# A change to a kernel

A Trainium2 kernel in raw Bass. Each change is traced through the code before it is run; then its result is given, and at the end why.

## The inputs

From the reference program:

~~~python
D_MODEL = 1024
BATCH = 1
SEQ = 512
DEPTH = 1
CTX_LEN = 256
GRID_W = 64
N_MIXERS = 2
EPS = 1e-6
N_MOD = 6
HG_EXPAND = 128
HG_HEADS = D_MODEL // HG_EXPAND
HG_DV = D_MODEL // HG_HEADS
HG_CHUNK = 64
N_HG_PROJ = 5
POOL_WINDOWS = (2, 4, 8, 16)
POOL_GROUPS = len(POOL_WINDOWS)
POOL_GDIM = D_MODEL // POOL_GROUPS
N_EXPERTS = 16
N_EXPERT_GROUPS = 4
EXPERTS_PER_GROUP = N_EXPERTS // N_EXPERT_GROUPS
TOP_K = 2
D_EXPERT = 256
DEPTH_2 = 2
CHUNK = 64
N_CONV_LAYERS = (DEPTH_2 + 1) // 2
N_GDN_LAYERS = DEPTH_2 // 2
CONV_WIDTH = 3
GDN_HEADS = 8
GDN_HEAD_DIM = D_MODEL // GDN_HEADS
GDN_QK_DIM = GDN_HEADS * GDN_HEAD_DIM
GDN_V_DIM = GDN_HEADS * GDN_HEAD_DIM
GDN_CONV_WIDTH = 4
GDN_IN_DIM = 2 * GDN_QK_DIM + 2 * GDN_V_DIM + 2 * GDN_HEADS
N_GROUPS = 8
EXPERTS_PER_GROUP_2 = 8
N_EXPERTS_2 = N_GROUPS * EXPERTS_PER_GROUP_2
D_EXPERT_2 = D_MODEL // 4
D_SHARED = D_MODEL // 2
MOE_BLOCK = 128
NORM_EPS = 1e-6
_drawn_inputs = setup_inputs
def setup_inputs(seed=0):
    out = dict(first_inputs(seed))
    for name, value in second_inputs(seed + 1).items():
        if name != "x":
            out[name + "_2"] = value
    return out
def setup_inputs(seed=0):
    import zlib
    import numpy as np
    out = dict(_drawn_inputs(seed))
    spreads = {}
    factors = {'ctx': 27.267,
     'c_ctx': 6.793,
     'hg_lb_bwd': 2.975,
     'gdn_norm_w_2': 14.11,
     'moe_group_b_2': 5.052,
     'moe_expert_b_2': 5.57,
     'hg_lb_fwd': 4.157}
    for name, (base, spread) in spreads.items():
        noise = np.random.default_rng([zlib.crc32(name.encode()), seed]).standard_normal(out[name].shape)
        drawn = base * np.exp(spread * noise) if base else spread * noise
        out[name] = __import__('jax').numpy.asarray(drawn.astype(out[name].dtype))
    for name, factor in factors.items():
        out[name] = (out[name] * factor).astype(out[name].dtype)
    return out
~~~

## The kernel

This version passes the check below. Parts that the changes do not touch are left out, as marked.

~~~python
F = 1024
NTOK = 512
NCTX = 256
EPS = 1e-6
class Dry:
    def __getattr__(self, name):
        return lambda *a, **k: self
    def __enter__(self):
        return self
    def __exit__(self, *a):
        return False
    def __gt__(self, other):
        return self
class Line:
    def __init__(self, name, sem, marks):
        self.name, self.sem, self.marks = name, sem, marks
    def begin(self, e):
        self.e, self.n, self.passed = e, 0, {}
    def mark(self, *label):
        self.n += 1
        if label:
            self.marks[label] = (self.sem, self.n)
        return self.sem, 1
    def here(self):
        return (self.sem, self.n)
    def end(self, name):
        self.marks["end", name, self.name] = self.here()
    def wait_ge(self, *marks):
        for m in marks:
            if m is not None and m[1] > self.passed.get(m[0], 0):
                self.e.wait_ge(m[0], m[1])
                self.passed[m[0]] = m[1]
# ... lines 33 to 39 left out
        self.sem, self.marks, self.n = sem, marks, 0
    def next(self, *label):
        self.n += 1
        if label:
            self.marks[label] = (self.sem, 16 * self.n)
        return self.sem, 16
# ... lines 46 to 52 left out
        self.which, self.held, self.n = list(which), held, 0
    def take(self, done):
        i = self.which[self.n % len(self.which)]
        self.n += 1
        before, self.held[i] = self.held.get(i), done
        return i, before
def program(nc, I, out):
# ... lines 60 to 65 left out
    i32 = mybir.dt.int32
# ... lines 67 to 73 left out
    def sem(name):
        return ctx.enter_context(nc.semaphore(name))
# ... lines 76 to 82 stand in the diff
                pass
    ring = sb("ring", [128, RINGN * 2048])
    ar = sb("arena", [128, 32256])
# ... lines 86 to 92 left out
    iota = sb("iota", [128, 128])
# ... lines 94 to 96 left out
    tile128 = sb("tile128", [128, 4])
# ... lines 98 to 107 left out
    def view(off, *shape):
        n = 1
        for s in shape:
            n *= s
        v = ar[:, off:off + n]
        if len(shape) == 1:
            return v
        names = "abcd"[:len(shape)]
        return v.rearrange(f"p ({' '.join(names)}) -> p {' '.join(names)}", **dict(zip(names, shape)))
    def part(off):
        return second[AR0 + off][:, :].rearrange("p (k n) -> p k n", k=8)
    def bc(a, *shape):
        return a.to_broadcast([a.shape[0], *shape])
    marks, bank_of, slot_of, pair_of = {}, {}, {}, {}
    state = {}
# ... lines 123 to 129 stand in the diff
    d_comb = [sem(f"d_comb{i}") for i in range(8)]
    d_over = [[sem(f"d_over{j}_{i}") for i in range(n)] for j, n in enumerate((7, 8, 8))]
    def at(*label):
        m = marks.get(label)
        if m is None and not state["dry"]:
            raise KeyError(label)
        return m
# ... lines 137 to 146 left out
    def banks(*which):
        return Turn(which, state["banks"])
    def slots(*which):
        return Turn(which, state["slots"])
    def meet(line, name):
        line.wait_ge(*(at("end", name, o) for o in ("pe", "ve", "ac", "gp") if o != line.name), line.here())
    def bank(*label):
        return PS[:, bank_of.get(label, 0), :]
    def take(turn, *label, done=None):
        bank_of[label], before = turn.take(done or ("ev", *label))
        if before:
            P.wait_ge(at(*before))
        return PS[:, bank_of[label], :]
    def mm(o, l, r, st, sp):
        return P.e.matmul(o, l, r, start=st, stop=sp)
# ... lines 162 to 167 left out
    def act(o, i, f, *label, **kw):
        A.wait_ge(A.here())
        A.e.activation(o, i, f, **kw).then_inc(*A.mark(*label))
    def tables():
        A.e.preload_act_table_set("natural_log_exp_and_others")
    def tt(o, a, b, op, *label):
        V.wait_ge(V.here())
        V.e.tensor_tensor(o, a, b, op).then_inc(*V.mark(*label))
    def ts(o, a, s1, s2, op0, op1, *label):
        V.wait_ge(V.here())
        if s2 is None:
            V.e.tensor_scalar(o, a, s1, None, op0).then_inc(*V.mark(*label))
        else:
            V.e.tensor_scalar(o, a, s1, s2, op0, op1).then_inc(*V.mark(*label))
    def stt(o, a, s, b, op0, op1, *label):
        V.wait_ge(V.here())
        V.e.scalar_tensor_tensor(o, a, s, b, op0, op1).then_inc(*V.mark(*label))
# ... lines 185 to 187 left out
    def cp(o, a, *label):
        V.wait_ge(V.here())
        V.e.tensor_copy(o, a).then_inc(*V.mark(*label))
    def recip(o, a, *label):
        V.wait_ge(V.here())
        V.e.reciprocal(o, a).then_inc(*V.mark(*label))
    def gtt(o, a, b, op, *label):
        G.wait_ge(G.here())
        G.e.tensor_tensor(o, a, b, op).then_inc(*G.mark(*label))
    def gcp(o, a, *label):
        G.wait_ge(G.here())
        G.e.tensor_copy(o, a).then_inc(*G.mark(*label))
    def fill(o, v, *label):
        G.wait_ge(G.here())
        G.e.memset(o, v).then_inc(*G.mark(*label))
    def sel(o, i, pattern, base, cm, *label, op=ALU.is_ge, fillv=0.0):
# ... lines 204 to 219 stand in the diff
        load(turn, src, 8, ("lo", *label), *label)
    def pair(*label):
        i = pair_of.get(label, 0)
        return [second[4 * 2048][:, (2 * i + j) * 2048:(2 * i + j + 1) * 2048].rearrange("p (k n) -> p k n", k=8) for j in range(2)]
    def high(done, *label):
        pair_of[label], before = state["pairs"]["turn"].take(done)
        A.wait_ge(at("ld", *label), at(*before) if before else None)
        act(pair(*label)[0], unit(*label), ACT.Copy, "hi", *label)
    def low(*label):
        hi, lo = pair(*label)
        V.wait_ge(at("ld", *label), at("hi", *label))
        tt(lo, unit(*label), hi.bitcast(f32), ALU.subtract, "lo", *label)
    def rsqrt(s, n, *label):
        act(s, s, ACT.Ln, scale=1.0 / n, bias=epsc[:, 0:1])
# ... lines 234 to 252 left out
    for name, src in (("gnorm", I["hg_gnorm"][0]), ("rb", I["router_b"]),
                      ("gb0", I["moe_group_b_2"][0]), ("eb0", I["moe_expert_b_2"][0]),
                      ("gb1", I["moe_group_b_2"][1]), ("eb1", I["moe_expert_b_2"][1]),
                      ("alog", I["gdn_a_log_2"][0]), ("dt", I["gdn_dt_bias_2"][0])):
# ... lines 257 to 270 left out
    xn_d = nc.dram_tensor("xn_d", (NTOK, F), f32, kind="Internal").ap()
# ... lines 272 to 306 left out
        G.e.iota(ioti, pattern=[[1, 128]], base=0, channel_multiplier=0).then_inc(*G.mark())
# ... lines 308 to 317 left out
    MODS = [(I["w_mod"][0], 0, 2, colA[:, BM:BM + 48], m1)]
# ... lines 319 to 323 left out
        which = MODS[n // 24][1]
# ... lines 325 to 342 left out
    def mod_ve(g):
        _, _, nv, bias, dest = MODS[g // 6]
# ... lines 345 to 355 left out
        for j, r, src in STAGED:
            S.e.dma_start(stage[r:r + src.shape[0], j, :], src).then_inc(*D("stage").next("ld", "stage"))
        turn = slots(*range(8))
        for n in range(8):
            mod_sp(n, turn)
        for o, src in ROWS:
            S.e.dma_start(o, src.partition_broadcast(128)).then_inc(*D("rows").next("ld", "rows"))
    def first_pe():
        turn = state["all"] = banks(0, 1, 2, 4, 5, 6, 7)
# ... lines 365 to 420 left out
    h2 = part(17408), part(23552)
# ... lines 422 to 426 left out
        turn = slots(0, 1)
        turn.n = 1
# ... lines 429 to 436 left out
        turn = state["all"]
# ... lines 438 to 488 left out
        act(lt, lt, ACT.Exp, scale=-1.0)
# ... lines 490 to 549 left out
        turn = slots(0, 4)
# ... lines 551 to 564 left out
        hi, lo = h2p[5]
# ... lines 566 to 581 left out
        hi, lo = h2p[7]
# ... lines 583 to 590 left out
        turn = state["body"]
# ... lines 592 to 631 left out
        for _ in proj_pe(0):
# ... lines 633 to 635 left out
        for _ in proj_pe(1):
# ... lines 637 to 663 left out
        label = ("hq", h) if key == "q" else ("h", it)
# ... lines 665 to 732 left out
        for _ in elem_ac(0):
# ... lines 734 to 761 left out
        label = ("hq", h) if key == "q" else ("h", it)
        V.wait_ge(at("ld", "h", key, h), at("hi", *label))
        hi, lo = h2p[slot]
# ... lines 765 to 821 left out
        before = None
# ... lines 823 to 848 left out
        for _ in elem_ve(0):
# ... lines 850 to 924 left out
        hi, lo = pair(name, u)
# ... lines 926 to 963 left out
        turn = slots(0, 1)
# ... lines 965 to 969 left out
        turn = slots(2, 3, 0)
# ... lines 971 to 982 left out
        turn = state["all"]
# ... lines 984 to 1060 left out
    def gate_gp():
# ... lines 1062 to 1064 left out
        G.wait_ge(G.here())
# ... lines 1066 to 1069 left out
        for i, a in enumerate(abm):
            G.e.dma_start(a.rearrange("p (s k) -> p s k", k=8), ab_d[i].rearrange("s (p k) -> p s k", p=128),
                          allow_slow_non_contiguous=True).then_inc(*D("abp").next("ld", "abp"))
    XN, H2T = view(4096, 4, F), view(8192, 8, 512)
    RT0 = 12288
    XG = [view(16384 + 1024 * i, F) for i in range(3)]
    XGT = [view(19456 + 1024 * i, 8, 128) for i in range(2)]
    SG = [view(21504 + 256 * i, 256) for i in range(2)]
# ... lines 1078 to 1083 stand in the diff
    RTY = view(31816, 64)
    FROW = view(27136, F)
    def square(src, c, *label):
        act(DIAG, src, ACT.Square, accum_out=rs[:, c:c + 1])
        rsqrt(rs[:, c:c + 1], F, *label)
    def norm_x(name, t):
        A.wait_ge(at("sq2", name, t))
        act(XN[:, t, :], x[:, t, :], ACT.Copy, "xn", name, t, scale=rs[:, 4 + t:5 + t])
    def norm_mixed_ve(name, t):
        V.wait_ge(at("sq2", name, t))
# ... lines 1094 to 1175 left out
    class Moe:
        def __init__(self, i, before, NE, ab_, weights, shared, gate_col, router):
# ... lines 1178 to 1189 left out
            tmp, NB, NOV = self.tmp, self.NB, self.NOV
# ... lines 1191 to 1199 left out
            if i == 0:
                self.L, self.t1, self.t2 = tmp(4, 16), tmp(16), tmp(16)
            else:
# ... lines 1203 to 1215 stand in the diff
            for s in shape:
                n *= s
            o = view(self.place, *shape)
            self.place += n
            assert self.place <= 14336
            return o
    MO = [Moe(0, "h", 16, abm[0], (I["moe_w_gate"][0], I["moe_w_up"][0], I["moe_w_down"][0]), None, m1[:, 40:48, 0], [I["router_w"]])]
# ... lines 1223 to 1226 left out
    def maybe(line, cond, body, *arrivals):
        n0, passed, a0 = line.n, dict(line.passed), [a.n for a in arrivals]
# ... lines 1229 to 1234 left out
        line.passed = passed
# ... lines 1236 to 1244 left out
    def router_sp(m):
        if m.i:
            S.wait_ge(at("ps", "L", m.i - 1))
        c = 0
        for src in m.router:
# ... lines 1250 to 1261 stand in the diff
                load(turn, m.weights[w][m.G_ * n + h].rearrange("(p k) n -> p k n", p=128), (8, 8, 2)[w], done_with(m, n, w), "m", m.i, n, w, h)
    def done_with(m, n, w):
        return ("ps", "down", m.i, n) if w == 2 else ("ps", "gu", m.i, n, w)
    def moe_load_more(m, turn, n, count):
        ring_ = [state["ring"][i] for i in range(8)]
        for w in range(3):
            for h in range(m.G_):
                j = m.G_ * (n - m.NS) + h
                wt, k = m.weights[w], (8, 8, 2)[w]
                def fetch():
                    src = None
                    if not state["dry"]:
                        e = S.e.value_load(m.eii[0:1, j:j + 1], min_val=0, max_val=m.NE - 1)
                        src = wt[bass.ds(e, 1)].rearrange("a (p k) n -> p (a k) n", p=128)
                    load(turn, src, k, done_with(m, n, w), "m", m.i, n, w, h)
                if h:
# ... lines 1278 to 1329 stand in the diff
        P.wait_ge(at("xg", m.i, n))
        for k in range(8):
            i = tr((ba, bb)[k // 4][:, (k % 4) * 128:(k % 4) * 128 + 128], XG[n % 3][:, k * 128:(k + 1) * 128])
        i.then_inc(*P.mark("ps", "turn", m.i, n))
    def gate_up_pe(m, n):
        turn = state["units"]
        b2 = take(turn, "gu", m.i, n, 0), take(turn, "gu", m.i, n, 1)
        P.wait_ge(at("ev", "ta", m.i, n), at("ev", "tb", m.i, n))
        for w, b in enumerate(b2):
            P.wait_ge(*(at("ld", "m", m.i, n, w, h) for h in range(m.G_)))
# ... lines 1340 to 1343 left out
            i.then_inc(*P.mark("ps", "gu", m.i, n, w))
    def hidden_pe(m, n):
        b = take(state["units"], "hid", m.i, n)
        P.wait_ge(at("ev", "gu", m.i, n, 1))
# ... lines 1348 to 1350 left out
    def down_pe(m, n):
        turn = state["units"]
        b2 = take(turn, "down", m.i, n, 0), take(turn, "down", m.i, n, 1)
        P.wait_ge(at("ev", "hid", m.i, n), *(at("ld", "m", m.i, n, 2, h) for h in range(m.G_)))
        us = [unit("m", m.i, n, 2, h, k=2) for h in range(m.G_)]
        for f, b in enumerate(b2):
            for k in range(2):
# ... lines 1358 to 1377 stand in the diff
                P.wait_ge(at("ld", "sd", m.i, 0), at("ld", "sd", m.i, 1), at("ev", "sh", m.i, 1, 1, 1))
                for k in range(4):
                    i = mm(b, SHA[:, k, t * 128:(t + 1) * 128], unit("sd", m.i, k // 2, k=2)[:, k % 2, n * 512:(n + 1) * 512], k == 0, k == 3)
                i.then_inc(*P.mark("ps", "sd", m.i, t, n))
# ... lines 1382 to 1389 left out
    def prep_ve(m, step):
# ... lines 1391 to 1393 left out
        else:
            b = bank("crow", m.i)
            V.wait_ge(at("ps", "crow", m.i))
            if m.i:
                rows_ = vec[:, m.place_b:m.place_b + 72]
# ... lines 1399 to 1403 left out
    def logits_pe(m, t):
        b = bank("L", m.i)
        P.wait_ge(at("ev", "h2T", m.i, t, 0), at("ev", "h2T", m.i, t, 1), at("wr", m.i))
# ... lines 1407 to 1409 left out
    def positions_pe(m):
# ... lines 1411 to 1415 left out
        mm(o[:, 1:5], onesb[:, :], M[:, 0:4], False, False)
        mm(o[:, 2:5], onesb[:, :], M[:, 0:3], False, False)
# ... lines 1418 to 1424 stand in the diff
        for n in range(8):
# ... lines 1426 to 1433 stand in the diff
            P.wait_ge(at("xn", m.before, t))
            for k in range(8):
                i = tr(b2[k // 4][:, (k % 4) * 128:(k % 4) * 128 + 128], XN[:, t, k * 128:(k + 1) * 128])
                if k % 4 == 3:
                    i.then_inc(*P.mark("ps", "h2T", m.i, t, k // 4))
            if t:
# ... lines 1440 to 1460 stand in the diff
                row_pe(DIAG, "frow", state["side"])
        count = count_of(m, P)
        hidden_pe(m, m.NS - 1)
# ... lines 1464 to 1474 stand in the diff
        V.wait_ge(at("ps", "turn", m.i, n), at("ps", "gu", m.i, n - 2, 1) if n > 1 else None)
        for k in range(4):
            ts(XGT[i][:, k, :], b[:, k * 128:(k + 1) * 128], m.ab[:, k:k + 1], m.ab[:, 8 + k:9 + k], ALU.mult, ALU.add, "ev", "ta", m.i, n)
    def gate_up_ve(m, n):
        V.wait_ge(at("ps", "gu", m.i, n, 1), at("ev", "gu", m.i, n, 0), at("ps", "hid", m.i, n - 2) if n > 1 else None)
        tt(AA[n % 2].rearrange("s (k p) -> s k p", k=2), SG[n % 2].rearrange("s (p k) -> s k p", k=2),
           bank("gu", m.i, n, 1)[:, 0:256].rearrange("s (p k) -> s k p", k=2), ALU.mult, "ev", "gu", m.i, n, 1)
    def hidden_ve(m, n):
# ... lines 1483 to 1503 stand in the diff
            yield
    BIG = 1024.0
    def first_max(a, n, g, oh, mx, cand, mn=None, label=()):
# ... lines 1507 to 1512 left out
    def one_hots(m, n):
        op3 = RTX[:, 0:4 * m.R].bitcast(bf16).rearrange("p (t k) -> p t k", k=m.R)
        oba = RTX[:, 512:512 + 8 * n].rearrange("p (t k) -> p t k", k=n)
        obp, obt = (RTX[:, o:o + 4 * n].bitcast(bf16).rearrange("p (t k) -> p t k", k=n) for o in (768, 896))
        return op3, oba, obp, obt
    f8 = lambda a: a.rearrange("p t n -> p (t n)")
# ... lines 1519 to 1522 left out
        hi = m.hh.bitcast(i32)
# ... lines 1524 to 1530 left out
    def unit_hots(m, n0, n1, *label):
        n = n1 - n0
        _, oba, obp, obt = one_hots(m, n)
        tt(oba, bc(iota[:, n0:n1].unsqueeze(1), 8, n), bc(f8(m.uu).unsqueeze(2), 8, n), ALU.is_equal)
        ts(obp, oba, tok1[:, 0:1], None, ALU.mult, None)
        wide = lambda a: a.rearrange("p (t m) k -> p t (m k)", m=2)
# ... lines 1537 to 1542 left out
    def index_ve(m, name, n0, n1, label):
        b = bank(name, m.i)[0:m.R, 0:n1 - n0]
# ... lines 1545 to 1550 stand in the diff
        V.wait_ge(at("ps", "L", m.i))
# ... lines 1552 to 1621 left out
    def more_places_ve(m, step):
        NE, NTH, NOV = m.NE, m.NTH, m.NOV
        if step == 0:
# ... lines 1625 to 1630 left out
            V.wait_ge(V.here())
# ... lines 1632 to 1636 left out
        elif step == 1:
            pp, ee, oo, bb, ff = m.pp, m.ee, m.oo, m.bb, m.ff
# ... lines 1639 to 1642 left out
            ts(ff, bb, 1.0, None, ALU.min, None)
            stt(oo, bb, float(NE - 1), oo, ALU.add, ALU.add)
# ... lines 1645 to 1663 stand in the diff
    def moe_ve(m):
        route_ve(m)
        gates_of_ve(m, 0)
        more_places_ve(m, 0)
# ... lines 1668 to 1707 stand in the diff
        V.wait_ge(at("ev", ("row", m.i), 1), at("ev", "frow", 1) if m.i == 0 else None)
        tiles_ve(mix, final if m.i == 0 else lambda t: post_ve(f"m{m.i}", t))
    def turn_ac(m, n):
        i, b = n % 2, bank("tb", m.i, n)
        A.wait_ge(at("ps", "turn", m.i, n), at("ps", "gu", m.i, n - 2, 1) if n > 1 else None)
        for k in range(4, 8):
            act(XGT[i][:, k, :], b[:, (k - 4) * 128:(k - 3) * 128], ACT.Identity, "ev", "tb", m.i, n, scale=m.ab[:, k:k + 1], bias=m.ab[:, 8 + k:9 + k])
    def gate_up_ac(m, n):
# ... lines 1716 to 1732 stand in the diff
        A.wait_ge(at("ps", "h2T", m.i, t, 1))
        act(H2T[:, 4:8, t * 128:(t + 1) * 128], bank("h2T", m.i, t, 1).rearrange("p (k s) -> p k s", s=128), ACT.Copy, "ev", "h2T", m.i, t, 1)
    def moe_ac(m):
        A.wait_ge(at("ld", "abp"))
# ... lines 1737 to 1747 left out
        more = shared_ac(m) if m.shared else iter(())
        turn_ac(m, 0)
        for n in range(m.NS):
            gate_up_ac(m, n)
            if n == m.NS - 1:
# ... lines 1753 to 1763 stand in the diff
            if n == 6 and m.i == 0:
# ... lines 1765 to 1774 left out
        if m.i == 0:
            A.wait_ge(at("w12", m.i))
            for t in range(4):
# ... lines 1778 to 1784 stand in the diff
            A.e.dma_start(out[0, t * 128:(t + 1) * 128, :], x[:, t, :]).then_inc(*D("out").next("out"))
        tiles_ac(name if m.i < 2 else None, first, (lambda t: again_ac(name, t)) if m.i < 2 else stored)
    def gather_gp(m, n):
        d = D(f"xg{n % 3}") if n < m.NS else state["over"][m.i][n - m.NS]
        G.wait_ge(at("idx" if n < m.NS else "idx2", m.i), at("xn_d", m.i), at("zx", m.i), at("ps", "turn", m.i, n - 3) if n > 2 else None)
# ... lines 1790 to 1793 left out
    def moe_gp(m):
        G.wait_ge(at(*m.after))
        fill(m.M[:, 4:5], 0.0, "mz", m.i)
        for o in XG:
# ... lines 1798 to 1810 stand in the diff
                out=m.ybuf[i], out_offset=None, in_=m.y_d, in_offset=bass.IndirectOffsetOnAxis(ap=m.yi[:, i // 2, i % 2:i % 2 + 1], axis=0),
                bounds_check=m.NY - 1, oob_is_err=False).then_inc(*state["comb"][i].next("comb", m.i, i))
# ... lines 1813 to 1829 left out
        turn = slots(0, 1, 2, 3)
# ... lines 1831 to 1835 left out
    def conv_pe():
        turn = state["all"]
        transposed2_pe(XN, "c0", turn, at("xn", "m0", 3))
        for n, (p, s) in enumerate(TODO):
            wp = pair("cv", n)
            P.wait_ge(at("hi", "cv", n), at("lo", "cv", n))
            b2 = take(turn, "cv", n, 0), take(turn, "cv", n, 1)
# ... lines 1843 to 1954 left out
    tok = lambda n: slice(64 * n, 64 * n + 64)
# ... lines 1956 to 1962 left out
        turn = state["all"]
# ... lines 1964 to 1974 left out
    def gates_pe():
        turn = state["all"]
# ... lines 1977 to 1985 left out
        for x_, (m, src) in enumerate(((mf, gg), (b64, gg), (ident, beta))):
            o = b[:, 32 * x_:32 * x_ + 32].rearrange("p (t c i) -> p t c i", c=2, i=4)
            for c in range(2):
                for g, hv in enumerate(HV):
                    i = mm(o[hv, :, c, :], m[:, 64 * c:64 * c + 64], src[:, :, 4 * g:4 * g + 4], True, True)
# ... lines 1991 to 1997 stand in the diff
        transposed2_ve(hG, "hG", abn[1][0], hGf)
# ... lines 1999 to 2040 left out
        act(g1, g1, ACT.Exp, scale=-1.0)
# ... lines 2042 to 2054 left out
        for _ in range(12):
# ... lines 2056 to 2058 left out
        for _ in range(8):
            next(N, None)
            next(U)
        for _ in N:
# ... lines 2063 to 2072 left out
        for _ in U:
# ... lines 2074 to 2123 left out
        turn, T = state["sol"], Ts[i % 2]
        bk2, bq = take(turn, "kk", i), take(turn, "qk", i)
        P.wait_ge(*(at("made", m, i) for m in range(4)))
        for b, s, label in ((bk2, 1, "kk"), (bq, 0, "qk")):
# ... lines 2128 to 2138 left out
        b, b2 = take(turn, "p2", i), take(turn, "p2t", i)
# ... lines 2140 to 2193 left out
        hi, lo = gparts[j % 2]
# ... lines 2195 to 2392 left out
        hi, lo = pair("go", u)
# ... lines 2394 to 2429 left out
        turn = state["all"] = banks(4, 5, 6, 7, 0, 1, 2, 3)
# ... lines 2431 to 2535 left out
    def gdn_sp():
# ... lines 2537 to 2544 left out
        turn = slots(3, 0)
        for u in range(1, 4):
            load2(turn, cols_of(w_out, 256 * u), "go", u)
        S.wait_ge(at("lo", "oT2", 1, 3))
        S.e.dma_start(x, x_d.rearrange("(t p) d -> p t d", p=128)).then_inc(*D("x2").next("ld", "x2"))
        state["slots"].update({s_: ("ps", "rc", 7, 1) for s_ in (1, 2)})
        state["slots"].update({s_: ("ps", "go", 3, 1) for s_ in (4, 5, 6, 7)})
    def sync(e):
# ... lines 2553 to 2557 left out
        gate_sp()
# ... lines 2559 to 2565 stand in the diff
        P.begin(e)
# ... lines 2567 to 2647 left out
~~~

## The check

Each version is built for the chip and then run in the instruction-level simulator with its race detector on. The run must end, and the outputs must be finite and agree with the reference within bounds. A version can fail by a data race, a semaphore race, a deadlock, NaN or inf, wrong values, a read of memory that it has not written, or a refusal by the build. The simulator fills memory that was never written with NaN and refuses most reads of bytes that still belong to an earlier tile.

## Change 1, to the kernel above

~~~diff
--- before.py
+++ after.py
@@ -76,7 +76,7 @@
     RINGN = 8
     second = {}
     AR0 = RINGN * 2048
-    for at_, n in ((2048, 2 * 2048), (6 * 2048 + 1024, 1024), (AR0 + 30976, 1024), (2 * 2048, 2 * 2048), (4 * 2048, 4 * 2048), *((AR0 + o, 4096) for o in (6144, 8192, 12288, 16384, 18432, 20480, 27136)),
+    for at_, n in ((2048, 2 * 2048), (6 * 2048 + 1024, 1024), (AR0 + 30976, 1024), (2 * 2048, 2 * 2048), (4 * 2048, 4 * 2048), (AR0 + 23040, 2048), (AR0 + 29184, 512), *((AR0 + o, 4096) for o in (6144, 8192, 12288, 16384, 18432, 20480, 27136)),
                    *((AR0 + o, 6144) for o in (0, 17408, 23552))):
         with nc.sbuf_tensor(f"before{at_}", [128, at_], f32):
             with nc.sbuf_tensor(f"second{at_}", [128, n], f32r) as second[at_]:
@@ -123,7 +123,7 @@
     P, V, A, G = (Line(n, sem(n + "_done"), marks) for n in ("pe", "ve", "ac", "gp"))
     S = Line("sp", None, marks)
     d_ring = [sem(f"d_ring{i}") for i in range(8)]
-    d_more = [sem(f"d_more{i}") for i in range(7)]
+    d_more = [sem(f"d_more{i}") for i in range(9)]
     names_of_loads = ("xc", "xl", "stage", "rows", "z0", "z1", "zq", "x", "wba", "x2", "router0", "router1", "router2",
                       "xn_d0", "xn_d1", "xn_d2", "y0", "y1", "xg0", "xg1", "xg2", "x_d", "out", "zero", "ab_d", "abp")
     d_sem = {n: sem("d_" + n) for n in names_of_loads}
@@ -204,16 +204,16 @@
         G.wait_ge(G.here())
         G.e.affine_select(out=o, in_=i, pattern=pattern, compare_op=op, fill=fillv,
                           base=base, channel_multiplier=cm).then_inc(*G.mark(*label))
-    EXTRA = {8: 14336, 9: 4096, 10: 6144, 11: 29768, 12: 23040, 13: 27136, 14: 25088}
-    def unit(*label, k=8):
+    EXTRA = {8: 14336, 9: 4096, 10: 6144, 11: 29768, 12: 23040, 13: 27136, 14: 25088, 15: 14336, 16: 15360}
+    def unit(*label, k=8, n=2048):
         s = slot_of.get(label, 0)
-        a = ring[:, s * 2048:(s + 1) * 2048] if s < RINGN else view(EXTRA[s], 2048)
+        a = ring[:, s * 2048:s * 2048 + n] if s < RINGN else view(EXTRA[s], n)
         return a.rearrange("p (k n) -> p k n", k=k)
-    def load(turn, src, k, done, *label):
+    def load(turn, src, k, done, *label, n=2048):
         slot_of[label], before = turn.take(done)
         if before:
             S.wait_ge(at(*before))
-        S.e.dma_start(unit(*label, k=k), src).then_inc(*state["ring"][slot_of[label]].next("ld", *label))
+        S.e.dma_start(unit(*label, k=k, n=n), src).then_inc(*state["ring"][slot_of[label]].next("ld", *label))
     def cols_of(w, c0):
         return w[:, c0:c0 + 256].rearrange("(k p) n -> p k n", p=128)
     def load2(turn, src, *label):
@@ -1078,6 +1078,8 @@
     AA = [view(22016 + 256 * i, 256) for i in range(2)]
     AT = [view(22528 + 256 * i, 2, 128) for i in range(2)]
     YB = [view(23040 + 1024 * i, F) for i in range(2)]
+    YP = [second[AR0 + 23040][:, 1024 * i:1024 * i + 1024] for i in range(2)]
+    WT = second[AR0 + 29184][:, :]
     GROW, DIAG = view(25088, F), view(26112, F)
     SHA = view(27136, 4, 512)
     RTX = view(29768, 2048)
@@ -1203,13 +1205,16 @@
                 self.gl, self.psel, self.sgate = tmp(4, 8), tmp(4), tmp(4)
             self.nov, self.ove, self.ovs, self.cn = (tmp(NE) for _ in range(4))
             self.pp, self.ee, self.oo, self.bb, self.ff, self.hh, self.rr, self.uu = (tmp(4, 2) for _ in range(8))
-            self.yi = tmp(4, 2).bitcast(i32)
+            if i == 0:
+                self.yi = tmp(4, 2).bitcast(i32)
+            else:
+                self.tokf, self.ws = tmp(NB, 4), tmp(NB)
             self.tz, self.idx = tmp(NB), tmp(NB).bitcast(i32)
             self.ei, self.eii, self.nvi = tmp(NOV), tmp(NOV).bitcast(i32), tmp(1).bitcast(i32)
             self.ybuf = [view(o + 1024 * j, F) for o, k in ((16384, 4), (14336, 2), (29768, 2)) for j in range(k)]
             self.bias = lbc[:, 0:self.NR]
             self.place_b = PLACE[f"gb{i - 1}"] if i else None
-            self.rate, self.row_at = (self.G_ + 1) // 2, 4 if i else 3
+            self.row_at = 10 if i else 3
             self.after = ("ps", {"h": "wo", "c": "co", "g": "go"}[before], 3, 1)
         def tmp(self, *shape):
             n = 1
@@ -1250,12 +1255,6 @@
             n = src.shape[1]
             S.e.dma_start(m.wr[:, :, c:c + n], src.rearrange("(p k) n -> p k n", p=128), allow_slow_non_contiguous=True).then_inc(*D(f"router{m.i}").next("router", m.i))
             c += n
-    def first_gates_sp(m, hs_):
-        free = {12: ("ps", "cv", 11, 1) if m.i == 1 else ("ps", "rc", 7, 1), 14: ("sq2", m.before, 3)}
-        free[13] = free[12]
-        for h in hs_:
-            state["slots"][12 + h] = free[12 + h]
-            load(slots(12 + h), m.weights[0][h].rearrange("(p k) n -> p k n", p=128), 8, done_with(m, 0, 0), "m", m.i, 0, 0, h)
     def moe_load(m, turn, n, ws, hs_=None):
         for w in ws:
             for h in hs_ or range(m.G_):
@@ -1278,52 +1277,63 @@
                     maybe(S, count > j, fetch, *ring_)
                 else:
                     fetch()
-    def shared_sp(m, n):
-        sgw, suw, sdw = m.shared
-        when = lambda k: n == k // m.rate
-        wide = lambda w, p: w[:, 256 * p:256 * p + 256].rearrange("(p k) n -> p k n", p=128)
-        down = lambda j: sdw[256 * j:256 * j + 256, :].rearrange("(k p) n -> p k n", p=128)
-        if n == -2:
-            state["slots"][8] = m.after
-            load(slots(8), wide(sgw, 0), 8, ("ps", "sh", m.i, 0, 1, 0), "sh", m.i, 0, 0)
-        if n == -1:
-            S.wait_ge(at("xn_d", m.i), at("ps", "h2T", m.i, 3, 1))
-            state["slots"][9] = state["slots"][10] = None
-            load(slots(9), wide(suw, 0), 8, ("ps", "sh", m.i, 0, 1, 1), "sh", m.i, 0, 1)
-            load(slots(10), wide(sgw, 1), 8, ("ps", "sh", m.i, 1, 1, 0), "sh", m.i, 1, 0)
-        if when(6):
-            load(slots(8), wide(suw, 1), 8, ("ps", "sh", m.i, 1, 1, 1), "sh", m.i, 1, 1)
-            state["slots"][11] = ("idx2", m.i)
-            load(slots(11), down(0), 2, ("ps", "sd", m.i, 3, 1), "sd", m.i, 0)
-        if when(8):
-            load(slots(9), down(1), 2, ("ps", "sd", m.i, 3, 1), "sd", m.i, 1)
+    def side_steps(n):
+        return 2 if n in (1, 3, 5, 12) else 1
+    def piece_sp(m, q):
+        p, w, h = q // 4, q // 2 % 2, q % 2
+        src = m.shared[w][:, 256 * p:256 * p + 256].rearrange("(p h k) n -> p h k n", h=2, k=4)[:, h]
+        load(slots(15 + h), src, 4, ("ps", "sh", m.i, p, w, h), "sh", m.i, p, w, h, n=1024)
+    def shared_down_sp(m, j):
+        load(slots((11, 8)[j]), m.shared[2][256 * j:256 * j + 256, :].rearrange("(k p) n -> p k n", p=128), 2, ("ps", "sd", m.i, 3, 1), "sd", m.i, j)
+    def expert_sp(m, turn, n, w, h):
+        load(turn, m.weights[w][m.G_ * n + h].rearrange("(p k) n -> p k n", p=128), 8, done_with(m, n, w), "m", m.i, n, w, h)
+    def begin_sp(m, turn):
+        free = ("ps", "cv", 11, 1) if m.i == 1 else ("ps", "rc", 7, 1)
+        state["slots"].update({12: free, 13: free, 14: ("sq2", m.before, 3), 15: m.after, 16: m.after, 9: None, 10: None})
+        expert_sp(m, slots(12), 0, 0, 0)
+        expert_sp(m, slots(13), 0, 0, 1)
+        for w, h in ((0, 2), (0, 3), (1, 0), (1, 1)):
+            expert_sp(m, turn, 0, w, h)
+        for q in range(2):
+            piece_sp(m, q)
+        for n, w, h in ((0, 1, 2), (0, 1, 3), (1, 0, 0), (1, 0, 1)):
+            expert_sp(m, turn, n, w, h)
+        S.wait_ge(at("xn_d", m.i), at("ps", "h2T", m.i, 3, 1))
+        expert_sp(m, slots(9), 1, 0, 2)
+        expert_sp(m, slots(10), 1, 0, 3)
+        expert_sp(m, slots(14), 1, 1, 0)
+        for q in range(2, 4):
+            piece_sp(m, q)
+        for h in range(1, 4):
+            expert_sp(m, turn, 1, 1, h)
     def moe_sp(m, turn):
         if m.shared:
-            first_gates_sp(m, (0, 1))
-            shared_sp(m, -2)
-            moe_load(m, turn, 0, (0,), (3,))
-            moe_load(m, turn, 0, (1,))
-            moe_load(m, turn, 1, (0,), (0, 1, 2))
-            first_gates_sp(m, (2,))
-            shared_sp(m, -1)
-            moe_load(m, turn, 1, (0,), (3,))
-            moe_load(m, turn, 1, (1,))
+            begin_sp(m, turn)
         else:
             moe_load(m, turn, 0, (0, 1))
             moe_load(m, turn, 1, (0, 1))
         for n in range(m.NS):
+            if m.shared and n in (2, 3, 4, 6):
+                piece_sp(m, {2: 4, 3: 5, 4: 6, 6: 7}[n])
+            if m.shared and n in (5, 9):
+                if n == 5:
+                    state["slots"][11] = ("tokf2", m.i)
+                else:
+                    state["slots"][8] = ("ps", "sh", m.i, 1, 1, 1)
+                shared_down_sp(m, n // 9)
             if n:
                 moe_load(m, turn, n - 1, (2,))
             if 0 < n < m.NS - 1:
                 moe_load(m, turn, n + 1, (0, 1))
-            if m.shared:
-                shared_sp(m, n)
             if n == 4 and m.i < 2:
                 router_sp(MO[m.i + 1])
         count = count_of(m, S)
         moe_load(m, turn, m.NS - 1, (2,))
         overflow(m, S, count, lambda n: moe_load_more(m, turn, n, count), *(state["ring"][i] for i in range(8)))
-        S.wait_ge(at("comb", m.i, 7))
+        if m.shared:
+            S.wait_ge(at("ps", "cm", m.i, m.NB - 1, 3, 1))
+        else:
+            S.wait_ge(at("comb", m.i, 7))
     def turn_pe(m, n):
         turn = state["units"]
         ba, bb = take(turn, "ta", m.i, n), take(turn, "tb", m.i, n)
@@ -1358,20 +1368,29 @@
                 for h in range(m.G_):
                     i = mm(b[m.hs2[h], :], AT[n % 2][:, k, m.hs2[h]], us[h][:, k, f * 512:(f + 1) * 512], k == 0, k == 1)
         i.then_inc(*P.mark("ps", "down", m.i, n))
+    def combine_pe(m, n):
+        P.wait_ge(at("W", m.i, n), at("ev", "down", m.i, n, 1))
+        for t in range(4):
+            for f in range(2):
+                b = take(state["units"], "cm", m.i, n, t, f)
+                for j in range(2):
+                    i = mm(b, WT[:, 128 * t:128 * t + 128], YP[j][:, 512 * f:512 * f + 512], j == 0, j == 1)
+                i.then_inc(*P.mark("ps", "cm", m.i, n, t, f))
     def shared_pe(m):
         turn = state["side"]
         for p in range(2):
-            for f in range(2):
-                for w in range(2):
-                    b, u = take(turn, "sh", m.i, p, f, w), unit("sh", m.i, p, w)
-                    P.wait_ge(at("ld", "sh", m.i, p, w))
-                    for k in range(8):
-                        P.wait_ge(at("h2", m.i, k))
-                        i = mm(b, u[:, k, f * 128:(f + 1) * 128], H2T[:, k, :], k == 0, k == 7)
-                        if k == 3:
-                            yield
-                    i.then_inc(*P.mark("ps", "sh", m.i, p, f, w))
-                    yield
+            for w in range(2):
+                b2 = [take(turn, "sh", m.i, p, w, f) for f in range(2)]
+                for h in range(2):
+                    u = unit("sh", m.i, p, w, h, k=4, n=1024)
+                    P.wait_ge(at("ld", "sh", m.i, p, w, h))
+                    for f, b in enumerate(b2):
+                        for k in range(4):
+                            P.wait_ge(at("h2", m.i, 4 * h + k))
+                            i = mm(b, u[:, k, f * 128:(f + 1) * 128], H2T[:, 4 * h + k, :], h + k == 0, h == 1 and k == 3)
+                        if f:
+                            i.then_inc(*P.mark("ps", "sh", m.i, p, w, h))
+                        yield
         for t in range(4):
             for n in range(2):
                 b = take(turn, "sd", m.i, t, n)
@@ -1418,7 +1437,7 @@
         mm(o[:, 3:5], onesb[:, :], M[:, 0:2], False, False)
         mm(o[:, 4:5], onesb[:, :], M[:, 0:1], False, True).then_inc(*P.mark("ps", "pos", m.i))
     def tokens_pe(m, name, n0, n1):
-        b = take(state["units"], name, m.i, done=({"tok": "idx", "tok2": "idx2"}[name], m.i))
+        b = take(state["units"], name, m.i, done=({"tok": "idx", "tok2": "idx2"}[name] if m.i == 0 else {"tok": "tokf", "tok2": "tokf2"}[name], m.i))
         o = b[0:m.R, 0:n1 - n0]
         op3, _, obp, obt = one_hots(m, n1 - n0)
         P.wait_ge(at("oh" + name, m.i))
@@ -1426,8 +1445,15 @@
             mm(o, op3[:, n, :], obp[:, n, :], n == 0, False)
             i = mm(o, op3[:, n, :], obt[:, n, :], False, n == 7)
         i.then_inc(*P.mark("ps", name, m.i))
+    def shares_pe(m, name, n):
+        b = take(state["units"], name, m.i)
+        op3, rows_ = share_hots(m, n)
+        P.wait_ge(at("oh" + name, m.i))
+        for j in range(8):
+            i = mm(b[0:m.R, 0:n], op3[:, j, :], rows_[:, j, :], j == 0, j == 7)
+        i.then_inc(*P.mark("ps", name, m.i))
     def moe_pe(m):
-        some, state["units"], state["side"] = banks(*range(7)), banks(*range(6)), banks(6, 7)
+        some, state["units"], state["side"] = banks(*range(7)), *((banks(*range(5), 7), banks(5, 6)) if m.shared else (banks(*range(6)), banks(6, 7)))
         take(banks(7), "L", m.i)
         for t in range(4):
             b2 = take(some, "h2T", m.i, t, 0), take(some, "h2T", m.i, t, 1)
@@ -1440,21 +1466,33 @@
                 logits_pe(m, t - 1)
         logits_pe(m, 3).then_inc(*P.mark("ps", "L", m.i))
         more = shared_pe(m) if m.shared else iter(())
+        next(more, None)
         positions_pe(m)
+        next(more, None)
         tokens_pe(m, "tok", 0, m.NS)
+        for _ in range(2):
+            next(more, None)
         turn_pe(m, 0)
         for n in range(m.NS):
             gate_up_pe(m, n)
+            if m.shared and n == 0:
+                shares_pe(m, "share", m.NS)
             if n:
                 hidden_pe(m, n - 1)
-            if n + 1 < m.NS:
+            if m.shared is None and n + 1 < m.NS:
                 turn_pe(m, n + 1)
             if n:
                 down_pe(m, n - 1)
-            for _ in range(m.rate):
+            if m.shared and n + 1 < m.NS:
+                turn_pe(m, n + 1)
+            if m.shared and n:
+                combine_pe(m, n - 1)
+            for _ in range(side_steps(n)):
                 next(more, None)
             if n == 1:
                 tokens_pe(m, "tok2", m.NS, m.NB)
+                if m.shared:
+                    shares_pe(m, "share2", m.NV)
             if n == m.row_at:
                 row_pe(DIAG, ("row", m.i), state["side"])
             if n == 6 and m.i == 0:
@@ -1464,11 +1502,15 @@
         for _ in more:
             pass
         down_pe(m, m.NS - 1)
+        if m.shared:
+            combine_pe(m, m.NS - 1)
         def one(n):
             turn_pe(m, n)
             gate_up_pe(m, n)
             hidden_pe(m, n)
             down_pe(m, n)
+            if m.shared:
+                combine_pe(m, n)
         overflow(m, P, count, one)
     def turn_ve(m, n):
         i, b = n % 2, bank("ta", m.i, n)
@@ -1483,21 +1525,40 @@
         V.wait_ge(at("ps", "hid", m.i, n), at("ps", "down", m.i, n - 2) if n > 1 else None)
         cp(AT[n % 2], bank("hid", m.i, n)[:, 0:256].rearrange("p (f s) -> p f s", s=128), "ev", "hid", m.i, n)
     def down_ve(m, n):
+        if m.shared:
+            for f in range(2):
+                V.wait_ge(at("ps", "down", m.i, n), at("hi", "y", m.i, n, f))
+                stt(YP[1][:, 512 * f:512 * f + 512], bank("down", m.i, n, f), m.ws[:, n:n + 1], YP[0][:, 512 * f:512 * f + 512].bitcast(f32),
+                    ALU.mult, ALU.subtract, "ev", "down", m.i, n, f)
+            return
         V.wait_ge(at("ps", "down", m.i, n), at("y", m.i, n - 2) if n > 1 else None)
         cp(YB[n % 2][:, 0:512], bank("down", m.i, n, 0), "ev", "down", m.i, n, 0)
-    SO = view(8192, 4, F)
+    def where_ve(m, n):
+        V.wait_ge(at("ps", "cm", m.i, n - 1, 3, 1) if n else None)
+        tt(WT.rearrange("p (t s) -> p t s", s=128), bc(iota[:, :].unsqueeze(1), 4, 128), bc(m.tokf[:, n, :].unsqueeze(2), 4, 128), ALU.is_equal, "W", m.i, n)
+    def combine_ve(m, n):
+        for t in range(4):
+            for f in range(2):
+                o, b = XN[:, t, 512 * f:512 * f + 512], bank("cm", m.i, n, t, f)
+                V.wait_ge(at("ps", "cm", m.i, n, t, f))
+                if n:
+                    tt(o, b, o, ALU.add, "ev", "cm", m.i, n, t, f)
+                else:
+                    cp(o, b, "ev", "cm", m.i, n, t, f)
     def shared_ve(m):
         for p in range(2):
-            for f in range(2):
-                yield from steps(3)
-                o = SHA[:, 2 * p + f, :]
-                V.wait_ge(at("ps", "sh", m.i, p, f, 1), at("ev", "sh", m.i, p, f, 0))
-                tt(o, o, bank("sh", m.i, p, f, 1), ALU.mult, "ev", "sh", m.i, p, f, 1)
+            for j in range(8):
+                if j == 7:
+                    for f in range(2):
+                        o = SHA[:, 2 * p + f, :]
+                        V.wait_ge(at("ps", "sh", m.i, p, 1, 1), at("ev", "sh", m.i, p, 0, f))
+                        tt(o, o, bank("sh", m.i, p, 1, f), ALU.mult, "ev", "sh", m.i, p, 1, f)
                 yield
         for t in range(4):
             for n in range(2):
+                o = XN[:, t, n * 512:(n + 1) * 512]
                 V.wait_ge(at("ps", "sd", m.i, t, n))
-                ts(SO[:, t, n * 512:(n + 1) * 512], bank("sd", m.i, t, n), m.sgate[:, t:t + 1], None, ALU.mult, None, "ev", "sd", m.i, t, n)
+                stt(o, bank("sd", m.i, t, n), m.sgate[:, t:t + 1], o, ALU.mult, ALU.add, "ev", "sd", m.i, t, n)
                 yield
     def steps(n):
         for _ in range(n):
@@ -1545,6 +1606,20 @@
         V.wait_ge(at("ps", name, m.i))
         ts(m.tz[0:m.R, n0:n1], b, 0.0, 5000.0, ALU.is_equal, ALU.mult)
         stt(m.idx[0:m.R, n0:n1], b, -1.0, m.tz[0:m.R, n0:n1], ALU.add, ALU.add, label, m.i)
+        if m.shared:
+            stt(m.tz[:, n0:n1], b, -1.0, m.tz[:, n0:n1], ALU.add, ALU.add, {"idx": "tokf", "idx2": "tokf2"}[label], m.i)
+    def columns_ve(m, n0, n1):
+        tt(m.tokf[:, n0:n1, :], bc(m.tz[:, n0:n1].unsqueeze(2), n1 - n0, 4), bc(tile128[:, :].unsqueeze(1), n1 - n0, 4), ALU.subtract)
+    def share_hots(m, n):
+        op3 = RTX[:, 1024:2048].rearrange("p (t k) -> p t k", k=128)
+        return op3, RTX[:, 640:640 + 8 * n].rearrange("p (t k) -> p t k", k=n)
+    def shares_ve(m, name, n):
+        op3, rows_ = share_hots(m, n)
+        tt(op3, bc(iota[:, :].unsqueeze(1), 8, 128), bc(f8(m.rr).unsqueeze(2), 8, 128), ALU.is_equal)
+        tt(rows_, one_hots(m, n)[1], bc(f8(m.w12).unsqueeze(2), 8, n), ALU.mult, "oh" + name, m.i)
+    def share_ve(m, name, n0, n1):
+        V.wait_ge(at("ps", name, m.i))
+        cp(m.ws[:, n0:n1], bank(name, m.i)[:, 0:n1 - n0], "ev", name, m.i)
     def route_ve(m):
         NE, eg = m.NE, m.eg
         b3 = bank("L", m.i)[:, 0:4 * m.NR].rearrange("p (t n) -> p t n", n=m.NR)
@@ -1645,19 +1720,26 @@
             tt(oo, oo, ee, ALU.subtract)
             tt(oo, oo, ff, ALU.mult)
             tt(ee, ee, oo, ALU.add)
-            stt(m.yi, ee, float(m.C), pp, ALU.mult, ALU.add, "yi", m.i)
+            if m.i == 0:
+                stt(m.yi, ee, float(m.C), pp, ALU.mult, ALU.add, "yi", m.i)
             unit_of(m)
             unit_hots(m, m.NS, m.NB)
             cp(m.rr, pp)
             row_hots(m, "ohtok2", m.i)
+            if m.shared:
+                shares_ve(m, "share2", m.NV)
         elif step == 2:
             big = RTX[:, 0:NOV * NE].rearrange("p (j e) -> p j e", e=NE)
             V.wait_ge(at("ps", "tok2", m.i))
+            if m.shared:
+                share_ve(m, "share2", m.NS, m.NB)
             tt(big, bc(m.ove.unsqueeze(1), NOV, NE), bc(iota[:, 0:NOV].unsqueeze(2), NOV, NE), ALU.is_le)
             red(m.ei, big, ALU.add)
             ts(m.eii, m.ei, float(NE - 1), None, ALU.min, None)
             cp(m.nvi, m.ove[:, NE - 1:NE], "ei", m.i)
             index_ve(m, "tok2", m.NS, m.NB, "idx2")
+            if m.shared:
+                columns_ve(m, m.NS, m.NB)
     def h2T_ve(m, t):
         V.wait_ge(at("ps", "h2T", m.i, t, 0))
         cp(H2T[:, 0:4, t * 128:(t + 1) * 128], bank("h2T", m.i, t, 0).rearrange("p (k s) -> p k s", s=128), "ev", "h2T", m.i, t, 0)
@@ -1668,40 +1750,56 @@
         more = shared_ve(m) if m.shared else iter(())
         turn_ve(m, 0)
         gates_of_ve(m, 1)
+        if m.shared:
+            shares_ve(m, "share", m.NS)
+            columns_ve(m, 0, m.NS)
+            where_ve(m, 0)
+            for _ in range(4):
+                next(more)
         for n in range(m.NS):
             gate_up_ve(m, n)
+            if m.shared and n == 0:
+                share_ve(m, "share", 0, m.NS)
             if n:
                 hidden_ve(m, n - 1)
-            if n + 1 < m.NS:
+            if m.shared is None and n + 1 < m.NS:
                 turn_ve(m, n + 1)
             if n:
                 down_ve(m, n - 1)
+            if m.shared and n + 1 < m.NS:
+                turn_ve(m, n + 1)
+            if m.shared and n:
+                combine_ve(m, n - 1)
+                where_ve(m, n)
             if n < 2:
                 more_places_ve(m, n + 1)
-            for _ in range(m.rate):
+            for _ in range(side_steps(n)):
                 next(more, None)
         count = count_of(m, V)
         hidden_ve(m, m.NS - 1)
         for _ in more:
             pass
         down_ve(m, m.NS - 1)
+        if m.shared:
+            combine_ve(m, m.NS - 1)
         def one(n):
+            if m.shared:
+                where_ve(m, n)
             turn_ve(m, n)
             gate_up_ve(m, n)
             hidden_ve(m, n)
             down_ve(m, n)
+            if m.shared:
+                combine_ve(m, n)
         overflow(m, V, count, one)
         def mix(t):
-            if m.shared is None:
-                V.wait_ge(at("a0", t))
-            else:
-                V.wait_ge(at("comb", m.i, 2 * t))
-                stt(XN[:, t, :], m.ybuf[2 * t], m.w12[:, t, 0:1], SO[:, t, :], ALU.mult, ALU.add)
+            if m.shared:
+                return
+            V.wait_ge(at("a0", t))
             V.wait_ge(at("comb", m.i, 2 * t + 1))
             stt(XN[:, t, :], m.ybuf[2 * t + 1], m.w12[:, t, 1:2], XN[:, t, :], ALU.mult, ALU.add, "mix", m.i, t)
-            if m.i == 0:
-                tt(XN[:, t, :], XN[:, t, :], GROW, ALU.mult)
-                tt(x[:, t, :], x[:, t, :], XN[:, t, :], ALU.add, "mix", m.i, t)
+            tt(XN[:, t, :], XN[:, t, :], GROW, ALU.mult)
+            tt(x[:, t, :], x[:, t, :], XN[:, t, :], ALU.add, "mix", m.i, t)
         def final(t):
             V.wait_ge(at("sq", "m0", t))
             stt(x[:, t, :], x[:, t, :], rs[:, t:t + 1], FROW, ALU.mult, ALU.mult, "x", "m0", t)
@@ -1716,17 +1814,23 @@
         A.wait_ge(at("ps", "gu", m.i, n, 0), at("ev", "gu", m.i, n - 2, 1) if n > 1 else None)
         act(SG[n % 2], bank("gu", m.i, n, 0)[:, 0:256], ACT.Silu, "ev", "gu", m.i, n, 0)
     def down_ac(m, n):
+        if m.shared:
+            for f in range(2):
+                A.wait_ge(at("ps", "down", m.i, n), at("ps", "cm", m.i, n - 1, 3, 1) if n else at("ev", "share", m.i), at("ev", "share2", m.i) if n >= m.NS else None)
+                act(YP[0][:, 512 * f:512 * f + 512], bank("down", m.i, n, f), ACT.Copy, "hi", "y", m.i, n, f, scale=m.ws[:, n:n + 1])
+            return
         A.wait_ge(at("ps", "down", m.i, n), at("y", m.i, n - 2) if n > 1 else None)
         act(YB[n % 2][:, 512:1024], bank("down", m.i, n, 1), ACT.Copy, "ev", "down", m.i, n, 1)
         A.wait_ge(at("ev", "down", m.i, n, 0), A.here())
         A.e.dma_start(m.y_d[128 * n:128 * n + 128, :], YB[n % 2]).then_inc(*D(f"y{n % 2}").next("y", m.i, n))
     def shared_ac(m):
         for p in range(2):
-            for f in range(2):
+            for j in range(8):
+                if j == 3:
+                    for f in range(2):
+                        A.wait_ge(at("ps", "sh", m.i, p, 0, 1), at("ps", "gu", m.i, 0, 0))
+                        act(SHA[:, 2 * p + f, :], bank("sh", m.i, p, 0, f), ACT.Silu, "ev", "sh", m.i, p, 0, f)
                 yield
-                A.wait_ge(at("ps", "sh", m.i, p, f, 0), at("ps", "gu", m.i, 0, 0))
-                act(SHA[:, 2 * p + f, :], bank("sh", m.i, p, f, 0), ACT.Silu, "ev", "sh", m.i, p, f, 0)
-                yield from steps(3)
     def h2T_ac(m, t):
         A.wait_ge(at("xn", m.before, t))
         A.e.dma_start(xn_d[128 * t:128 * t + 128, :], XN[:, t, :]).then_inc(*D(f"xn_d{m.i}").next("xn_d", m.i))
@@ -1753,11 +1857,13 @@
                 for _ in more:
                     pass
                 tables()
-            if n + 1 < m.NS:
+            if m.shared is None and n + 1 < m.NS:
                 turn_ac(m, n + 1)
             if n:
                 down_ac(m, n - 1)
-            for _ in range(m.rate):
+            if m.shared and n + 1 < m.NS:
+                turn_ac(m, n + 1)
+            for _ in range(4 * (n == 0) + side_steps(n)):
                 next(more, None)
             if n == m.row_at:
                 row_ac(GROW, ("row", m.i))
@@ -1778,7 +1884,7 @@
                 A.wait_ge(at("comb", m.i, 2 * t))
                 act(XN[:, t, :], m.ybuf[2 * t], ACT.Copy, "a0", t, scale=m.w12[:, t, 0:1])
         def first(t):
-            A.wait_ge(at("mix", m.i, t))
+            A.wait_ge(at("ev", "cm", m.i, m.NB - 1, t, 1) if m.shared else at("mix", m.i, t))
             square(x[:, t, :] if m.i == 0 else XN[:, t, :], t, "sq", name, t)
         def stored(t):
             A.wait_ge(at("x", name, t))
@@ -1798,13 +1904,16 @@
             fill(o, 0.0, "zx", m.i)
         for n in range(m.NS):
             gather_gp(m, n)
-            if n == 3:
-                G.wait_ge(at("sq2", m.before, 3), at("ps", "gu", m.i, 0, 0))
+            if n == (5 if m.shared else 3):
+                G.wait_ge(at("sq2", m.before, 3), at("ps", "gu", m.i, 1, 1) if m.shared else None)
                 row_gp(m.gate_col, DIAG, ("row", m.i))
             if n == 6 and m.i == 0:
                 row_gp(colD[:, 64:72], DIAG, "frow", at("ps", ("row", m.i), 1))
         count = count_of(m, G)
         overflow(m, G, count, lambda n: gather_gp(m, n))
+        if m.shared:
+            fill(RTY[:, 0:1], 0.0, "passed", m.i)
+            return
         G.wait_ge(at("yi", m.i), at("y", m.i, m.NB - 2), at("y", m.i, m.NB - 1))
         for i in range(8):
             G.e.indirect_dma_start(
@@ -1991,7 +2100,7 @@
         i.then_inc(*P.mark("ps", "gc"))
         yield
     def gates_first_ve():
-        V.wait_ge(at("comb", 1, 7), V.here())
+        V.wait_ge(at("ps", "cm", 1, MO[1].NB - 1, 3, 1), at("passed", 1), V.here())
         V.e.memset(WBA[:, :, 16:32], 0.0).then_inc(*V.mark("wba0"))
         V.end("gdn")
         meet(V, "gdn")
@@ -2559,7 +2668,7 @@
         state["slots"].update({s: ("ps", "wo", 3, 1) for s in (4, 5, 6, 7)})
         moe_sp(MO[0], slots(4, 5, 6, 7, 0, 1, 2, 3))
         conv_sp()
-        moe_sp(MO[1], slots(4, 5, 6, 7, 0, 1, 2, 3))
+        moe_sp(MO[1], slots(0, 1, 2, 3, 4, 5, 6, 7))
         gdn_sp()
         moe_sp(MO[2], slots(1, 2, 3, 0, 4, 5, 6, 7))
     def tensor(e):
~~~

### Trace

1. Hunks in order.
 - f32r aliases are added at AR0+23040 (2048 words) and AR0+29184 (512).
 - `d_more` goes from 7 to 9. `EXTRA` gains 15 and 16, and `unit`/`load` take `n`.
 - `YP` and `WT` views are added. For shared blocks `yi` gives way to `tokf` and `ws`, and `row_at` becomes 10.
 - SP gets a new prologue, and the shared gate and up weights arrive as eight half pieces.
 - PE gains `combine_pe` and `shares_pe`. Shared side banks become 5 and 6; units become 0-4 and 7.
 - VE gains `where_ve`, `combine_ve` and the share helpers. Shared output is added into XN.
 - ACT writes the high part of y and changes its Silu trips. GpSimd moves the gate row and drops the combine gathers.
 - The waits on `comb` become waits on `cm` and `passed`. The ring order of MO[1] changes.

2. Slots and semaphores. `EXTRA` reaches 16; ids 8 to 16 need nine `d_more` semaphores, and there are nine. Slot 15 is 14336..15360 and slot 16 is 15360..16384. Both lie under slot 8 (14336..16384). Slot 8 is reloaded at n=9 with hold `("ps","sh",m.i,1,1,1)`, the last PE read of both halves. Closed.

3. Do `YP` and `WT` overlap live data? YP is 23040..25088, which is slot 12. That slot holds unit (0,0,0), last read by gu 0 of w 0. The first YP write waits `("ps","down",m.i,0)`, a later PE mark. WT is 29184..29696; SHA and slot 13 end at 29184, and RTX starts at 29768. The gap is 584 words. The place of `m.wr` is in left-out lines. `router_sp(MO[i+1])` at n=4 waits only for `("ps","L",m.i)`, so a `wr` in this gap would collide with WT; the printed lines do not place it there. This stays open.

4. YP reuse. `down_ac(n)` waits `("ps","cm",m.i,n-1,3,1)`, so PE has finished both YP halves; that PE work waited for `("ev","down",m.i,n-1,1)`, so VE has finished reading YP[0] too. VE writes YP[1] after `("hi","y",m.i,n,f)`, which inherits that order. ACT first waits `("ev","share",m.i)` for `ws`, and `share2` for n>=NS. VE reads bank f only after ACT's read of f; meanwhile ACT can read only the other bank. The Trainium skill's PSUM page says that reads of one bank and quadrant by two engines collide; these accesses are ordered.

5. Arithmetic. ACT stores round(b*ws), and VE stores b*ws minus it. PE multiplies both by `WT`, whose `iota == tokf` is one-hot. For an empty row `tz` is 5000, then 4999, so no token column in 0..511 matches. For token 300, t=2 gives 300-256=44, if `tile128` holds 128*t as its name and shape suggest. K is rows and M is tokens, so the output is [token, feature]. Correct.

6. RTX. With n=16, `oba` is 512..640, share rows 640..768, obp 768..832, obt 896..960 and share op3 1024..2048: disjoint. VE rewrites them for share2 only after `share_ve` has waited `("ps","share",m.i)`. Before `big` is written, VE waits for both tok2 and share2. Slot 11 waits for `tokf2`, later still. `NV` and `R` are set in left-out lines; the forms agree if NV=NB-NS and R=128.

7. Side trips with NS=16, the count that makes 64 experts in fours. `shared_pe` has 16+8=24 yields. Four precede the loop. After n=0 the total is 5, after n=1 7, n=2 8, n=3 10, n=4 11, n=5 13, n=8 16, n=12 21 and n=15 24. VE has the same totals. ACT starts with five trips at n=0, then matches.
 - PE's fifth trip takes banks 5 and 6 again and needs `("ev","sh",m.i,0,0,f)`. ACT issues those on its fourth trip at n=0, after `turn_ac(1)`; PE issued `turn_pe(1)` earlier. No cycle.
 - Trip 13 needs ACT's p=1 Silu, issued at n=5 on ACT's twelfth trip.
 - VE's eighth trip at n=2 frees the banks for PE's ninth at n=3.

8. SP. The first eight ring loads fill the turn. Pieces 2 and 3 wait for sh 0,0,0 and 0,0,1, done on PE trips 2 and 4 before the loop. Units (1,1,1..3) then wait for gu 0, whose weights are all queued. At n=1, w 2 of unit 0 waits at most for gu 1 of w 0; loads of unit 2 wait for gu 1 and down 0, whose inputs were queued first.
 - Piece 4 at n=2 needs trip 6 (PE n=1). Piece 5 at n=3 needs trip 8 (n=2). Piece 6 at n=4 needs trip 10 (n=3). Piece 7 at n=6 needs trip 12 (n=5).
 - First uses are trips 9, 11, 13 and 15, all after the SP point that issues them. Slot 8 at n=9 waits for trip 16, at PE n=8, which needs only loads issued by SP n=8. After the loop SP loads w 2 of unit 15 without side waits. No cycle.

9. Banks of `cm`: eight takes over six unit banks. PE may wait for VE's `("ev","cm",...)`. Before `combine_ve(n-1)` VE needs hidden, down and turn(n+1), all issued by PE before `combine_pe(n-1)`. ACT likewise. Bank 7 comes from L, held as `("ev","L",m.i)`, the same label the old side turn used.

10. XN. Slots 9 and 10 cover XN and hold (1,0,2) and (1,0,3). Their load waits for `xn_d` and h2T. VE first writes XN at `cm` 0, after gu 1 on PE. The first sd addition is trip 17 at n=9, after `cp` has filled XN at n=1. ACT's `first` waits for `("ev","cm",m.i,NB-1,t,1)`, after every addition to that tile; skipped units rely on `maybe`, partly left out but used already for such marks.

11. DIAG. Slot 14 (25088..27136) holds (1,1,0). `row_gp` waits for gu 1,1; GROW is written after PE's row product. At m.i=0 the lost wait for gu 0,0 guarded slot 14, which that block never loads.

12. Removed waits. No printed shared path now asks for `comb`, `yi` or `y`; GpSimd returns after writing `passed`. Its RTY write follows the overflow counts, and no printed later VE line reads RTY. `gates_first_ve` waits for it and for the last `cm`. `tmp` grows by 96+24-8=112 words if NB=24, guarded by an assert whose total cannot be formed.

13. `pieces` use `(p h k)` with h=2, k=4, so row 8p+4h+k, the old `(p k)` row. Start is h+k==0 and stop is h=1,k=3; f=0 and f=1 use separate banks, so no start clears the other group. Correct.

14. Weighing. The riskiest access is the YP/WT reuse across three engines, closed by the wait on `("ps","cm",m.i,n-1,3,1)`. The open doubt is the 584-word gap around WT and the router preload, whose deciding line is left out. No printed line gives a fault, so the forecast is a pass with that reserve.

Verdict before the run: it passes the check (chance of passing: 64 in 100).

### Result

The version passed the check.

## Why change 1 passed

A near version failed with a data race:

~~~text
RaceCondition: Single-core race (core 0)
WRITE(second28672) without proper synchronization with prior op READ(arena) which is Pool_sequencer instruction #224, but this WRITE is only synchronized with Pool_sequencer instructions through #223.
Prior Instruction I-29548 :  PL TensorLoad wait:S[ve_done]>=1038 out=[R[Pool_tmp_load_arena_29547]] in=[dt.int32@arena_set+14256:[[32256, 1], [1, 1]]] 
Current Instruction I-26609 : DVE TensorTensor wait:S[ve_done]>=1450 out=[dt.float32r@second28672_set+1536:[[4096, 128], [1, 512]]] in=[dt.float32@arena_set+26112:[[32256, 128], [1, 512]], dt.float32@second24576_set+1536:[[4096, 128], [1, 512]]] op=AluOpType.subtract  update:S[ve_done]++1
~~~

From that version to this one:

~~~diff
--- before.py
+++ after.py
@@ -1913,4 +1913,5 @@
         overflow(m, G, count, lambda n: gather_gp(m, n))
         if m.shared:
+            fill(RTY[:, 0:1], 0.0, "passed", m.i)
             return
         G.wait_ge(at("yi", m.i), at("y", m.i, m.NB - 2), at("y", m.i, m.NB - 1))
@@ -2100,5 +2101,5 @@
         yield
     def gates_first_ve():
-        V.wait_ge(at("ps", "cm", 1, MO[1].NB - 1, 3, 1), V.here())
+        V.wait_ge(at("ps", "cm", 1, MO[1].NB - 1, 3, 1), at("passed", 1), V.here())
         V.e.memset(WBA[:, :, 16:32], 0.0).then_inc(*V.mark("wba0"))
         V.end("gdn")
~~~

The easiest place to break was the tail of `moe_gp`. Its overflow path makes the Pool sequencer load values from the block's temporaries. The old wait `at("comb", 1, 7)` on VE was met by a gather that Pool issued after those loads, so it covered them too. The change drops those gathers for shared blocks. The last `cm` mark comes from PE, and it orders nothing that Pool's sequencer does after the last gather that PE's work depended on.

The near version shows the gap. Pool instruction #224 is a `TensorLoad` of `arena_set+14256`. The later DVE subtract writes `second28672_set+1536`, 512 wide. That alias begins at arena word 28672 - 16384 = 12288, so the write covers 13824 to 14336, and 14256 is inside. VE was ordered with Pool only through #223.

The passing version adds `fill(RTY[:, 0:1], 0.0, "passed", m.i)` after `overflow(...)`. It is a Pool instruction with an increment, placed behind the load in Pool's own stream. `gates_first_ve` waits `at("passed", 1)`. The deciding rule comes from the message: a write by one engine over bytes that another engine's sequencer has read needs synchronization with that sequencer's own stream, up to that read. Which temporary sits at 14256 is not printed; it is likely the overflow count. The chip was not run.

The trace in hindsight. The forecast was right. Step 12 is the nearest to the decisive place: it notes that the `RTY` write "follows the overflow counts" and that `gates_first_ve` waits for it. It never says what the wait protects, Pool's `TensorLoad` from the temporaries that gdn overwrites, and it weighs only readers of `RTY`. Step 14 names the YP/WT reuse as the riskiest access; step 4 closes the YP part soundly, and `where_ve` waits for the same `cm` mark before it rewrites `WT`. The recount agrees: 24 trips, 584 words in the gap, 112 more temporary words if NB is 24. Step 3 left `m.wr` open, step 5 read `tile128` by its name, and steps 6, 10 and 12 leaned on left-out sizes or on `maybe`. The pass settles those for the simulator's check only.

To carry over. When a change removes an engine's last semaphore-raising work and moves consumers to another engine's mark, list that engine's trailing sequencer reads, such as value loads of counts, and check that some later increment from the same engine is waited for before their memory is reused.
